# A change to a kernel

A Trainium2 kernel in raw Bass. Each change is traced through the code before it is run; then its result is given, and at the end why.

## The inputs

From the reference program:

~~~python
D_MODEL = 1024
BATCH = 1
SEQ = 256
DEPTH = 2
N_BRANCH = 4
MIX_W = D_MODEL // N_BRANCH
HEAD_DIM = 64
CONV_A_K = 31
NA_HEADS = MIX_W // HEAD_DIM
NA_ROWS = 8
NA_COLS = 16
GRID_W = 64
DIL_HEADS = MIX_W // HEAD_DIM
DIL_PAIRS = ((128, 1), (512, 4), (2048, 16))
SWA_Q_HEADS = MIX_W // HEAD_DIM
SWA_KV_HEADS = SWA_Q_HEADS // 2
SWA_WINDOW = 128
Q_BLOCK = 128
ROPE_THETA = 500000.0
ROPE_DIMS = HEAD_DIM // 4
D_FF = 2816
FFN_CONV_K = 3
EPS = 1e-6
NEG_INF = -1e30
IN_SIZES = (
    N_BRANCH * D_MODEL,
    2 * MIX_W,
    3 * NA_HEADS * HEAD_DIM,
    3 * DIL_HEADS * HEAD_DIM,
    SWA_Q_HEADS * HEAD_DIM,
    2 * SWA_KV_HEADS * HEAD_DIM,
)
N_IN = sum(IN_SIZES)
IN_SPLITS = [int(s) for s in np.cumsum(IN_SIZES)[:-1]]
CTX_LEN = 256
N_MOD = 9
D_MIX = 1024
F_GROUPS = 4
F_GROUP_DIM = 64
F_W = F_GROUPS * F_GROUP_DIM
CONV_HEADS = 4
CONV_HEAD_DIM = 64
CONV_W = CONV_HEADS * CONV_HEAD_DIM
CONV_K = 3
MLA_HEADS = 8
QK_NOPE = 64
QK_ROPE = 32
V_DIM = 64
OFF_F = 0
def setup_inputs(seed=0):
    out = dict(first_inputs(seed))
    for name, value in second_inputs(seed + 1).items():
        if name != "x":
            out[name + "_2"] = value
    return out
def setup_inputs(seed=0):
    import zlib
    import numpy as np
    out = dict(_drawn_inputs(seed))
    spreads = {}
    factors = {'g_mix': 3.826,
     'gate_b': 8.0,
     'a_conv_b': 5.487,
     'a_ln_g': 4.441,
     'a_ln_b': 8.0,
     'na_qn': 8.0,
     'na_kn': 8.0,
     'na_rpb': 3.624,
     'dil_qn': 8.0,
     'dil_kn': 8.0,
     'swa_qn': 8.0,
     'swa_kn': 8.0,
     'swa_sink': 8.0,
     'g_ffn': 2.687,
     'ffn_conv_b': 5.36,
     'ctx_2': 5.291,
     'ffn1_norm_2': 8.0,
     'mix_norm_2': 7.998,
     'q_norm_2': 64.0,
     'w_uq_2': 2.941,
     'kv_norm_2': 64.0,
     'ffn2_norm_2': 64.0,
     'final_norm_2': 8.162}
    for name, (base, spread) in spreads.items():
        noise = np.random.default_rng([zlib.crc32(name.encode()), seed]).standard_normal(out[name].shape)
        drawn = base * np.exp(spread * noise) if base else spread * noise
        out[name] = __import__('jax').numpy.asarray(drawn.astype(out[name].dtype))
    for name, factor in factors.items():
        out[name] = (out[name] * factor).astype(out[name].dtype)
    return out
~~~

## The kernel

This version passes the check below. Parts that the changes do not touch are left out, as marked.

~~~python
from contextlib import ExitStack
import numpy as np
import concourse.bass as bass
from concourse import mybir
ALU = mybir.AluOpType
ACT = mybir.ActivationFunctionType
F32 = mybir.dt.float32
F32R = mybir.dt.float32r
AX_X = mybir.AxisListType.X
P = 128
DEPTH = 2
D = 1024
DC = D // P
# ... lines 14 to 27 left out
N_MOD = 9
# ... lines 29 to 31 left out
MOD_UNITS = N_MOD * D // 256
MOD_HALF = MOD_UNITS // 2
MOD_AHEAD = 24
MOD_GROUP = MOD_UNITS // 3
MOD_TWICE = (2, 4, 6, 8)
UNIT = 2048
RAW = 4
# ... lines 39 to 41 left out
def table_arrays():
    t = {}
# ... lines 44 to 50 stand in the diff
    cos, sin, rot = np.ones((DH, SEQ)), np.zeros((DH, SEQ)), np.zeros((DH, DH))
    for i in range(8):
        cos[i] = cos[i + 8] = np.cos(ang[:, i])
        sin[i] = sin[i + 8] = np.sin(ang[:, i])
        rot[i + 8, i] = -1.0
        rot[i, i + 8] = 1.0
    t["cos1"], t["sin1"], t["rot1"] = np.tile(cos, (2, 1)), np.tile(sin, (2, 1)), np.kron(np.eye(2), rot)
    q = (np.arange(2)[None, :, None] * P + np.arange(P)[:, None, None])
    k = np.arange(SEQ)[None, None, :]
# ... lines 60 to 62 left out
    t["dil_bias"] = np.where(count > 0, 0.0, NEG).reshape(P, -1)
    t["swa_bias"] = np.where(abs(d) <= 128, 0.0, NEG).reshape(P, -1)
    w = np.arange(P)[:, None] % GRID_W
# ... lines 66 to 71 left out
    for axis, at in enumerate((pos // GRID_W, pos % GRID_W)):
        ang = (at.astype(np.float32)[None, :] * inv[:, None]).astype(np.float32).astype(np.float64)
        for half in range(2):
            r = slice(axis * 16 + half * 8, axis * 16 + half * 8 + 8)
            cos[r], sin[r] = np.cos(ang), np.sin(ang)
# ... lines 77 to 79 left out
    t["cos2"], t["sin2"], t["rot2"] = np.tile(cos, (4, 1)), np.tile(sin, (4, 1)), np.kron(np.eye(4), rot)
    a = 2 * np.pi * np.outer(np.arange(64), np.arange(64)) / 64
    t["dft_d"] = np.concatenate([np.kron(np.eye(2), np.cos(a)), np.kron(np.eye(2), np.sin(a))], 1) / 8
    a = 2 * np.pi * (np.outer(np.arange(SEQ), np.arange(SEQ)) % SEQ) / SEQ
    t["dft_c"] = (np.cos(a) / 16).reshape(2, P, SEQ).transpose(1, 0, 2).reshape(P, -1)
    t["dft_s"] = (-np.sin(a) / 16).reshape(2, P, SEQ).transpose(1, 0, 2).reshape(P, -1)
    at, where = 0, {}
    for name, v in t.items():
# ... lines 88 to 94 stand in the diff
    def __init__(self, name, n, shape, tiles, parts, split=True):
        self.name, self.n, self.shape, self.tiles, self.split = name, n, shape, tiles, split
        self.parts = [(lambda d: d, parts)] if callable(parts) else parts
        self.el = int(np.prod(shape))
        assert self.el <= UNIT
        self.s0 = self.t0 = None
        self.mods = {}
        self.loads = len(self.parts)
def plan_stream(A):
# ... lines 104 to 107 left out
    mod = [Phase(f"2.{l}.mod", MOD_UNITS, (DC, 256), 0, mod_cols(A["w_mod_2"][l]), split=False) for l in range(DEPTH)]
# ... lines 109 to 116 left out
        for name, first in (("naq", OFF_NA), ("nak", OFF_NA + 256), ("nav", OFF_NA + 512),
                            ("dilq", OFF_DIL), ("dilk", OFF_DIL + 256), ("dilv", OFF_DIL + 512)):
# ... lines 119 to 139 left out
        for name, first, width, tiles in (("q01", 1024, 256, 2), ("q2", 1280, 128, 1), ("kv", 1408, 256, 2)):
# ... lines 141 to 156 left out
    given = mod_order()
# ... lines 158 to 172 left out
        p.after = q
    ph[-1].after = None
    return ph, mod, order
def mod_order():
    given, u = {}, 0
    for l in range(DEPTH):
        for kind, k, gate in slots_block1():
# ... lines 180 to 188 left out
def mods_block2(l):
    if l == 0:
        return [[2 * k, 2 * k + 1] for k in range(MOD_AHEAD // 2)]
    return [[MOD_AHEAD + 2 * k, MOD_AHEAD + 2 * k + 1] for k in range(4)] + [[MOD_AHEAD + 8 + k] for k in range(4)]
def mods_block1(l, k):
    first = l * MOD_HALF + k + sum(1 for e in MOD_TWICE if e < k)
    return list(range(first, first + (2 if k in MOD_TWICE else 1)))
# ... lines 196 to 199 left out
def steps(eng, n, head=0):
# ... lines 201 to 214 left out
def build(nc, A, out, tables, where):
# ... lines 216 to 245 left out
    for r in rows:
        done, n = 0, r.shape[0]
# ... lines 248 to 256 left out
    with ExitStack() as ctx:
        def sem(name):
            return ctx.enter_context(nc.semaphore(name))
        def psum(name, shape):
            return ctx.enter_context(nc.psum_tensor(name, shape, F32))
        def sb_in(scope):
            return lambda name, shape, dt=F32: scope.enter_context(nc.sbuf_tensor(name, shape, dt))
        sb = sb_in(ctx)
        raw = sb("raw", [P, RAW, UNIT])
        whi = sb("whi", [P, 2, UNIT], F32R)
        wlo = sb("wlo", [P, 2, UNIT], F32R)
        x = sb("x", [P, DC, SEQ])
        sq = sb("sq", [P, 2, 512])
        root = sb("root", [P, 512])
        rstd = sb("rstd", [P, 512])
        few = sb("few", [P, 16])
# ... lines 273 to 283 stand in the diff
        peak = sb("peak", [P, 2, 2])
        npeak = sb("npeak", [P, 2, 2])
        psm = sb("psm", [P, 2, 2])
        esink = sb("esink", [P, 2, 2])
        rsum = sb("rsum", [P, 2, 2])
        sink = sb("sink", [P, DEPTH, 4])
        peak2 = sb("peak2", [P, 2, 4])
        npeak2 = sb("npeak2", [P, 2, 4])
        psm2 = sb("psm2", [P, 2, 4])
        rsum2 = sb("rsum2", [P, 2, 4])
        def tab(tile, names, name):
            first = where[names[0]][0]
            a, n = where[name]
            return tile[:, a - first:a - first + n]
# ... lines 298 to 362 left out
        stat = psum("stat", [P, 512])
        op_ = psum("op", [P, 512])
        acc, sp_, (ptp, rotp) = ([b[:, i * 512:(i + 1) * 512] for i in range(2)] for b in (acc2, sp2, turns))
# ... lines 366 to 372 stand in the diff
        def pcol_at(key, off, j, i):
            if i is None:
                return pcol(key, off + j)
            return par[:, bass.ds(i * 4 + (column[key] + off + j), 1)]
        s_raw = [sem(f"s_raw{r}") for r in range(RAW)]
# ... lines 378 to 382 left out
        s_shared = sem("s_shared")
# ... lines 384 to 432 left out
        s_cx = sem("s_cx")
        s_pad2 = sem("s_pad2")
# ... lines 435 to 442 stand in the diff
        s_f1e = sem("s_f1e")
        s_f2 = sem("s_f2")
# ... lines 445 to 507 left out
        def pairs_block2(last):
            out_ = []
            def score(h, q0, k0, n):
                r, rr = slice(DH * (h % 2), DH * (h % 2) + DH), slice(ROPE * (h % 4), ROPE * (h % 4) + ROPE)
                return [(qn[r, h // 2, q0:q0 + P], kn[r, h // 2, k0:k0 + n]),
                        (qrope[rr, h // 4, q0:q0 + P], krope[rr, k0:k0 + n])]
            for seg in range(1 if last else 2):
                for i in range(MLA_H // 2):
                    for tiles in (((0,), (1,)) if seg == 0 else ((0, 1),)):
                        q0 = seg * SEQ + P * tiles[0]
                        w = P * len(tiles)
                        out_.append(dict(
                            tiles=len(tiles),
                            scores=[[score(2 * i + e, seg * SEQ + P * t, seg * SEQ, 512 // len(tiles)) for t in tiles]
                                    for e in range(2)],
                            v=[[v2[:, 2 * seg + kt, VD * (2 * i + e):VD * (2 * i + e) + VD] for kt in range(512 // w)]
                               for e in range(2)],
                            w=w, hi=h2_hi[:, 4 + i, q0:q0 + w], lo=h2_lo[:, 4 + i, q0:q0 + w]))
            return out_
        def score_banks(b):
            return (sp2, acc2)[b % 2]
        slots1 = slots_block1()
# ... lines 530 to 535 left out
        def c2_done(l):
            return sum(2 * (1 if m == DEPTH - 1 else 2) for m in range(l + 1))
        plain_total = 8 * DEPTH + DC
        def norm_mod(l, i, nseg):
            return norm_x(nseg, None, h2_hi, h2_lo,
                          bias=lambda c, s: mods[:, l, 3 * i * DC + c, s:s + 1],
                          gain_of=lambda c, s: mod_gs[:, l, i, c, s:s + 1], split=l == DEPTH - 1 and i == 1)
# ... lines 543 to 548 left out
            return (sp_ if ring == 4 and j % 2 else acc)[(ph.t0 + ph.tiles * j + m) % 2]
        def down_bank(ph, j):
            pairs = (acc, sp_) if ph.name[0] == "1" else (sp_, acc)
            return pairs[j // 2 % 2][(ph.t0 + j) % 2]
# ... lines 553 to 559 stand in the diff
        @block.sync
        def _(sp):
            def load(ph, j, g, unit):
                dst = raw[:, g % RAW, 0:ph.el]
                dst = dst.rearrange("p (c n) -> p c n", c=ph.shape[0])
                for where_to, src in ph.parts:
                    sp.dma_start(where_to(dst), src(unit)).then_inc(s_raw[g % RAW], 16)
            def slot_free(g):
                if g < RAW:
                    return
                p, j = order[g - RAW]
                if p.split:
                    sp.wait_ge(s_lo, p.s0 + j + 1)
                else:
                    sp.wait_ge(s_modmm, mod_at(p, j) + 1)
            for ph in phases:
                head = ph.n if any(ph.mods.values()) else 0
                if head == 0 and ph.n > 2 * RAW:
                    for p, j in (order[g - RAW] for g in ph.g[0:RAW]):
                        if not p.split:
                            sp.wait_ge(s_modmm, mod_at(p, j) + 1)
                for j, i in steps(sp, ph.n, head):
                    if i is None:
                        slot_free(ph.g[j])
                        load(ph, j, ph.g[j], j)
                        for l, u in ph.mods[j]:
                            mod = mod_phases[l]
                            slot_free(mod.g[u])
                            load(mod, u, mod.g[u], u)
                    else:
                        sp.wait_ge(s_lo, sp.snap(i * 4 + (ph.s0 + j - RAW + 1)))
# ... lines 591 to 595 left out
        def _(pool):
            pool.memset(eps[:], EPS).then_inc(s_eps, 1)
            pool.memset(cond[:, :, :], 0.0).then_inc(s_condzero, 1)
            for b, p0, take, c0, c1, src in pieces[1::2]:
                pool.dma_start(prow[p0:p0 + take, b, c0:c1], src).then_inc(s_prow_odd, 16)
            for l in range(DEPTH):
                pool.dma_start(sink[:, l, :], A["swa_sink"][l:l + 1, :].broadcast_to([P, 4])).then_inc(s_sink, 16)
            pool.wait_ge(s_turned, 4 + row_turns)
            a, n = where[BLOCK1[0]][0], t1.shape[1]
            pool.dma_start(t1[:, :], tables[:, a:a + n]).then_inc(s_tab1, 16)
            for l in range(DEPTH):
                if l:
                    pool.wait_ge(s_accfree, by_name[f"1.{l}.glu"].t0)
                    a, n = where[BLOCK1[0]][0], t1.shape[1]
                    pool.dma_start(t1[:, :], tables[:, a:a + n]).then_inc(s_tab1, 16)
# ... lines 611 to 622 left out
                for j in range(1, BRANCHES):
                    for m in range(0, DC, 4):
# ... lines 625 to 627 left out
                        pool.tensor_tensor(gates[:, m:m + 4, :], gates[:, m:m + 4, :], gates[:, DC * j + m:DC * j + m + 4, :],
                                           ALU.add).then_inc(s_mix, 1)
            pool.wait_ge(s_accfree, by_name[f"1.{DEPTH - 1}.up"].t0)
            pool.dma_start(cstage[:, :, :], A["ctx_2"][0].rearrange("(t p) d -> p t d", p=P)).then_inc(s_cx, 16)
            for l in range(DEPTH):
                pool.wait_ge(s_accfree, by_name[f"2.{l}.in"].t0)
                a, n = where[BLOCK2[0]][0], t2.shape[1]
                pool.dma_start(t2[:, :], tables[:, a:a + n]).then_inc(s_tab2, 16)
# ... lines 636 to 638 left out
        def _(pe):
# ... lines 640 to 648 left out
            def norm(spec):
                if len(spec["chunks"]) == DC:
                    w_ = spec["width"]
                    pe.wait_ge(s_sum, n("sum", DC - 1))
                    if n("norm"):
                        pe.wait_ge(s_flat, n("norm"))
                    if n("mod"):
                        pe.wait_ge(s_modout, n("mod"))
                    pe.matmul(stat[:, 0:w_], spec["mat"], rstd[:, 0:w_], start=True, stop=False)
                    pe.wait_ge(s_sq, n("sq", sum(len(parts) for parts in spec["chunks"])))
# ... lines 659 to 672 left out
            def unit(name, j, i, hi, lo, width, weights, c0=0, ring=2):
# ... lines 674 to 676 left out
                for m in range(ph.tiles):
# ... lines 678 to 688 left out
                    bank = bank_of(ph, j, m, ring)[:, 0:width]
# ... lines 690 to 695 left out
            def first_units(name, hi, lo, width, fresh):
                ph = by_name[name]
                pe.wait_ge(s_accfree, ph.t0)
                for step in range(DC + LAG):
                    if step < DC:
                        pe.wait_ge(s_hl, n("hl", fresh))
                    for e, k in ((0, step), (1, step - LAG)):
# ... lines 703 to 706 left out
                        for m in range(2):
                            bank = bank_of(ph, e, m, 4)[:, 0:width]
# ... lines 709 to 715 left out
            def down(name, hi, lo, width, c0, alo0):
                ph = by_name[name]
                for j in range(DC):
# ... lines 719 to 721 left out
                    bank = down_bank(ph, j)[:, 0:width]
# ... lines 723 to 730 left out
            def values(t, hi, lo, c0, nk, tok, wcols, slot, width):
                if t >= 2:
                    pe.wait_ge(s_accfree, t - 1)
                bank = acc[t % 2][:, 0:width]
# ... lines 735 to 742 left out
            def scores(a, job):
# ... lines 744 to 746 left out
                bank = sp_[b % 2]
# ... lines 748 to 788 left out
            def pair_turn(a, job):
# ... lines 790 to 792 left out
                for e in range(2):
                    for c in range(4):
                        dst = e * 512 + ((c % 2) * 2 + c // 2 if job["tiles"] == 2 else c) * P
                        ins = pe.transpose(turns[:, dst:dst + P], pr2[:, b % 2, e, c * P:(c + 1) * P], ident)
# ... lines 797 to 806 left out
                ins.then_inc(s_o, 1)
            def mod_unit(l, u):
# ... lines 809 to 828 stand in the diff
                turn([stage[:, t, (c + e) * P:(c + e + 1) * P] for e in range(2) for t in range(2)])
            norm(norm_x(1, ("g_mix", 0), h1_hi, h1_lo))
# ... lines 831 to 834 left out
            for l in range(DEPTH):
# ... lines 836 to 851 left out
                for k in range(DC):
                    bank, cols = acc[ph.t0 % 2][:, 0:SEQ], slice(k * 256, k * 256 + P)
# ... lines 854 to 866 left out
                for kind, k, gate in slots1:
                    if kind == "prep":
                        norm(norm_heads(l, k))
                    if kind == "mean":
                        pe.wait_ge(s_conv, 2 * l + 1)
                        pe.wait_ge(s_flat, n("norm"))
                        for c in range(2):
                            ins = pe.matmul(stat[:, 0:SEQ], ones, y1[:, c, :], start=(c == 0), stop=(c == 1))
                        ins.then_inc(s_mean, 1)
                    if kind == "var":
                        norm(norm_conv(l))
                    if kind == "head" and k < 12:
# ... lines 879 to 885 left out
                    if kind == "head":
                        mine = mods_block1(l, k)
# ... lines 888 to 901 stand in the diff
                        if n("rot"):
                            pe.wait_ge(s_roped, rope_done(l, k) - 1)
                        w = 512 if k < 5 else 256
                        pe.matmul(rotp[:, 0:w], tab(t1, BLOCK1, "rot1"), head_tiles(k), start=True, stop=True).then_inc(s_rot, 1)
# ... lines 906 to 912 stand in the diff
                for j in range(BRANCHES):
                    if j == 0:
# ... lines 915 to 933 left out
            for l in range(DEPTH):
                nm = f"2.{l}."
                last = l == DEPTH - 1
# ... lines 937 to 947 left out
                T = SEQ if last else 512
# ... lines 949 to 987 left out
                pe.matmul(rotp[:, 0:SEQ], tab(t2, BLOCK2, "rot2"), krope[:, 0:SEQ], start=True, stop=True).then_inc(s_rot, 1)
# ... lines 989 to 1010 left out
                for m in range(2):
                    ins = pe.matmul(rotp[:, m * SEQ:(m + 1) * SEQ], tab(t2, BLOCK2, "rot2"), qrope[:, m, 0:SEQ],
# ... lines 1013 to 1015 left out
                pairs, mine = pairs_block2(last), mods_block2(l)
                pe.wait_ge(s_roped, rope2_done(l, 1))
                pe.wait_ge(s_f1e, 2 * n("four"))
                pe.wait_ge(s_f2lo, n("four"))
# ... lines 1020 to 1043 stand in the diff
                for j, i in steps(pe, 4):
                    unit(nm + "out", j, i, h2_hi, h2_lo, T, plain(256))
                ffn(nm + "ffn2", 1 if last else 2, norm_mod(l, 2, 1 if last else 2))
# ... lines 1047 to 1051 left out
                for c in range(0, DC, 4):
                    turn([fin[:, c + e, t * P:(t + 1) * P] for e in range(4)])
        @block.scalar
# ... lines 1055 to 1061 stand in the diff
                return act.activation(out_, in_, ACT.Copy, **kw)
            def round_next(name, j, i):
                ph = by_name[name]
                to, e = next_unit(ph, j)
                if to is None:
                    return
                s, el, slot = ph.s0 + j + 1, to.el, to.g[e] % RAW
                act.wait_ge(s_raw[slot], at(to.landed[e], 0, i, 4 * ph.loads))
# ... lines 1070 to 1081 stand in the diff
                src = (ptp, op_)[k % 2]
                w = int(np.prod(dst.shape[1:]))
# ... lines 1084 to 1086 left out
                copy(dst, src).then_inc(s_turned, 1)
# ... lines 1088 to 1092 left out
            def round_second(ph, part):
                s, slot, half = ph.s0 + 1, ph.g[1] % RAW, ph.el // 2
                cols = slice(part * half, part * half + half)
# ... lines 1096 to 1099 left out
                copy(whi[:, s % 2, cols], raw[:, slot, cols]).then_inc((s_half, s_hi)[part], 1)
# ... lines 1101 to 1148 left out
            def round_norm(spec):
                for src, lo_, w, g_, b_, hi, lo in spec["jobs"]:
# ... lines 1151 to 1155 left out
                    if b_ is None:
                        copy(hi, v).then_inc(s_hh, 1)
# ... lines 1158 to 1194 left out
            def pair_turned(a, job):
# ... lines 1196 to 1199 left out
                copy(prt2[:, b % 2, :, :], turns[:, :].rearrange("p (e k) -> p e k", e=2)).then_inc(s_pts, 1)
            def pair_hi(a, job):
                b = n("job") + a
                act.wait_ge(s_o, b + 1)
                copy(job["hi"], op_[:, 0:job["w"]]).then_inc(s_ohi, 1)
            def attend(jobs, k):
                if 0 <= k - 1 < len(jobs):
# ... lines 1207 to 1210 left out
                    copy(jobs[k - 1]["prt"][:, b % 2, :], ptp[:, :]).then_inc(s_pts, 1)
                if 0 <= k - 2 < len(jobs):
# ... lines 1213 to 1216 left out
                    copy(job["hi"], op_[job["rows"], 0:w]).then_inc(s_ohi, 1)
# ... lines 1218 to 1220 left out
            copy(whi[:, 0, 0:phases[0].el], raw[:, 0, 0:phases[0].el]).then_inc(s_hi, 1)
# ... lines 1222 to 1228 left out
            for l in range(DEPTH):
# ... lines 1230 to 1239 left out
                for q_, name in enumerate(("naq", "nak", "nav", "dilq", "dilk", "dilv", "swq", "swkv")):
                    round_next(nm + name, 0, None)
                    ph = by_name[nm + name]
                    for m in range(ph.tiles):
# ... lines 1244 to 1247 left out
                        else:
                            first = {"naq": 0, "nak": 2, "dilq": 4, "dilk": 6, "swq": 8, "swkv": 10}[name]
                            dst = qk[:, first + m, :]
                        tile_out(ph.t0 + m, dst, P if name == "swkv" and m >= 1 else SEQ).then_inc(s_accfree, 1)
                if l == 0:
                    act.wait_ge(s_condzero, 1)
                    act.wait_ge(s_turned, 4 + row_turns)
                    for s, key in enumerate(("c", "c_ctx")):
                        a = column[key]
                        act.activation(cond[:, :, s:s + 1], par[:, a:a + DC].rearrange("p (c a) -> p c a", a=1),
                                       ACT.Silu).then_inc(s_cond, 1)
                jobs = jobs_block1(l)
                for kind, k, gate in slots1:
                    if kind == "prep":
# ... lines 1262 to 1264 left out
                    if kind == "var":
                        squares(norm_conv(l), [(s_conv, 2 * l + 2)])
                        take_root(norm_conv(l))
                    if kind == "head" and k == 0:
                        act.wait_ge(s_zb, l + 1)
                        act.activation(sg_conv, y1[:, :, :], ACT.Tanh, scale=0.5).then_inc(s_zt, 1)
                    if gate is not None:
# ... lines 1272 to 1279 stand in the diff
                            t = ph.t0 + 2 * gate + m
                            act.wait_ge(s_acc, t + 1)
                            act.activation(gates[:, 2 * gate + m, :], acc[t % 2][:, 0:SEQ], ACT.Tanh, scale=0.5,
                                           bias=pcol(("gate_b", l), 2 * gate + m)).then_inc(s_accfree, 1)
                    if kind == "head" and k == 1:
                        act.wait_ge(s_ya, l + 1)
# ... lines 1286 to 1293 stand in the diff
                for c in range(2):
                    act.wait_ge(s_mix, 6 * l + 5 + c)
                    copy(h1_hi[:, 4 * c:4 * c + 4, :], gates[:, 4 * c:4 * c + 4, :], scale=0.5).then_inc(s_mixhi, 1)
# ... lines 1297 to 1302 left out
                for j, i in steps(act, FC, 2):
# ... lines 1304 to 1307 left out
                    if j >= 2:
                        act.wait_ge(s_af, at(FC * l - 1, j, i))
                        dst = a1_hi[:, j - 2, :] if i is None else a1_hi[:, bass.ds(i * 4 + (j - 2), 1), :].rearrange("p a t -> p (a t)")
                        copy(dst, af1[:, j % 2, :]).then_inc(s_ahi, 1)
# ... lines 1312 to 1318 left out
                for j in (FC, FC + 1):
                    act.wait_ge(s_af, FC * l + j - 1)
                    copy(a1_hi[:, j - 2, :], af1[:, j % 2, :]).then_inc(s_ahi, 1)
# ... lines 1322 to 1336 left out
            for l in range(DEPTH):
                nm = f"2.{l}."
                last = l == DEPTH - 1
                def ffn(name, nseg, spec, mods_ready, after, after_ph):
                    act.wait_ge(s_mod, mods_ready)
                    round_norm(spec)
                    T = nseg * SEQ
# ... lines 1344 to 1364 left out
                T = SEQ if last else 512
# ... lines 1366 to 1368 left out
                for j in range(4):
# ... lines 1370 to 1372 left out
                    for m in range(2):
                        act.wait_ge(s_acc, ph.t0 + 2 * j + m + 1)
                        bank = bank_of(ph, j, m, 4)[:, 0:T]
                        if j == 2:
                            copy(u2[:, m, 0:nseg, 1:1 + SEQ], bank.rearrange("p (s t) -> p s t", s=nseg)).then_inc(s_accfree, 1)
                        else:
                            copy((fr, cb)[j][:, m, 0:T], bank).then_inc(s_accfree, 1)
# ... lines 1380 to 1395 left out
                for seg in range(nseg):
                    f = n("four", 1)
                    for ch in range(2):
# ... lines 1399 to 1401 left out
                        copy(fab[:, ch, :, :], sp_[ch][:, :].rearrange("p (a b) -> p a b", a=2)).then_inc(s_f1e, 1)
# ... lines 1403 to 1405 left out
                    copy(h2_hi[:, 0:2, seg * SEQ:(seg + 1) * SEQ], ptp[:, :].rearrange("p (a b) -> p a b", a=2))\
# ... lines 1407 to 1413 left out
                round_next(nm + "ukv", 0, None)
                ph = by_name[nm + "ukv"]
# ... lines 1416 to 1434 stand in the diff
                        act.wait_ge(s_c2, j)
                        copy(h2_hi[:, 2 + ch, seg * SEQ:(seg + 1) * SEQ], conv_out(j)).then_inc(s_c2hi, 1)
                n("job", len(pairs))
                ns = 1 if last else 2
# ... lines 1439 to 1441 left out
                if last:
# ... lines 1443 to 1453 left out
        def _(dve):
            n = Count()
            def settle():
                dve.drain()
            def rest_next(name, j, i):
                ph = by_name[name]
                to, e = next_unit(ph, j)
# ... lines 1461 to 1481 left out
            def add_square(spec, c):
                w_ = spec["width"]
                squared = n("sq", len(spec["chunks"][c]))
                if c < DC - 1:
# ... lines 1486 to 1490 left out
                    else:
                        dve.tensor_tensor(rstd[:, 0:w_], rstd[:, 0:w_], v, ALU.add).then_inc(s_sum, 1)
                n("chunk", 1)
            def flatten(spec):
# ... lines 1495 to 1499 left out
                dve.transpose(root[:, 0:w_], stat[:, 0:w_]).then_inc(s_flat, 1)
            def scale_norm(spec, flat=False):
# ... lines 1502 to 1508 left out
                dve.transpose(rstd[:, 0:w_], inv[:, 0:w_ // 32].rearrange("p (b r) -> p b r", r=1)
                              .broadcast_to([P, w_ // 32, 32])).then_inc(s_rstd, 1)
                settle()
                late = None
                def rest(job, k):
# ... lines 1514 to 1518 left out
                    else:
                        dve.scalar_tensor_tensor(lo, v, b_, f32(hi), ALU.add, ALU.subtract).then_inc(s_hl, 1)
                for job in spec["jobs"]:
# ... lines 1522 to 1532 left out
                    late = (job, k)
# ... lines 1534 to 1587 left out
            def pair_peaks(a, job):
# ... lines 1589 to 1592 left out
                settle()
                dve.tensor_scalar(npeak2[:, b % 2, 0:seg], peak2[:, b % 2, 0:seg], -MLA_SCALE, None, ALU.mult)\
                   .then_inc(s_peak, 1)
            def pair_normalise(a, job):
# ... lines 1597 to 1600 left out
                settle()
                for i in range(seg):
                    e, t = divmod(i, job["tiles"])
                    pr = pr2[:, b % 2, e, t * w:(t + 1) * w]
                    ins = dve.tensor_scalar(pr, pr, rsum2[:, b % 2, i:i + 1], None, ALU.mult)
                ins.then_inc(s_prob, 1)
            def pair_lo(a, job):
                b = n("job") + a
                dve.wait_ge(s_ohi, b + 1)
                dve.tensor_tensor(job["lo"], op_[:, 0:job["w"]], f32(job["hi"]), ALU.subtract).then_inc(s_olo, 1)
# ... lines 1611 to 1620 stand in the diff
                settle()
                v = mods[:, l, :, :]
                for s_i in groups:
                    a = column[(("ffn1_norm_2", "mix_norm_2", "ffn2_norm_2")[s_i], l)]
                    g_ = par[:, a:a + DC].rearrange("p (c a) -> p c a", a=1).broadcast_to([P, DC, 2])
                    dve.scalar_tensor_tensor(mod_gs[:, l, s_i, :, :], v[:, (3 * s_i + 1) * DC:(3 * s_i + 2) * DC, :], 1.0, g_,
                                             ALU.add, ALU.mult)
# ... lines 1628 to 1630 left out
                settle()
            dve.wait_ge(s_hi, 1)
            dve.tensor_tensor(wlo[:, 0, 0:phases[0].el], raw[:, 0, 0:phases[0].el], f32(whi[:, 0, 0:phases[0].el]),
# ... lines 1634 to 1642 left out
            for l in range(DEPTH):
# ... lines 1644 to 1670 left out
                for h in range(4):
                    dve.wait_ge(s_flip, 4 * l + h + 1)
                    dve.tensor_tensor(rpb[:, h, :].rearrange("p (b c) -> p b c", c=GRID_W),
                                      (sp_[0], sp_[1], ptp, op_)[h][:, :].rearrange("p (b c) -> p b c", c=GRID_W),
                                      mask, ALU.add).then_inc(s_rpbm, 1)
                jobs = jobs_block1(l)
                for kind, k, gate in slots1:
                    if kind == "prep":
                        scale_norm(norm_heads(l, k))
                    if kind == "mean":
                        dve.wait_ge(s_mean, l + 1)
                        for m in range(2):
                            ins = dve.scalar_tensor_tensor(y1[:, m, :], stat[:, 0:SEQ], -1.0 / 256, y1[:, m, :],
                                                           ALU.mult, ALU.add)
                        ins.then_inc(s_conv, 1)
                    if kind == "var":
                        scale_norm(norm_conv(l))
                        settle()
                        for m in range(2):
                            ins = dve.tensor_scalar(y1[:, m, :], y1[:, m, :], pcol(("a_ln_b", l), m), None, ALU.add)
                        ins.then_inc(s_zb, 1)
                    if kind == "head" and k == 0:
                        dve.wait_ge(s_zt, l + 1)
                        dve.scalar_tensor_tensor(y1[:, :, :], sg_conv, 1.0, y1[:, :, :], ALU.add, ALU.mult).then_inc(s_ya, 1)
                    if kind == "head" and k < 12:
                        peaks(k, jobs[k], True)
                    if kind == "head":
                        attend(jobs, k)
# ... lines 1699 to 1713 stand in the diff
                        if k >= 2:
                            c_, s_ = (tab(t1, BLOCK1, w).rearrange("p (a t) -> p a t", a=1).broadcast_to([P, tiles, SEQ])
                                      for w in ("cos1", "sin1"))
                            dve.wait_ge(s_rot, n("rot", 1))
                            rt = hf[:, 0, 0:tiles * SEQ].rearrange("p (a t) -> p a t", a=tiles)
                            dve.tensor_tensor(rt, rotp[:, 0:tiles * SEQ].rearrange("p (a t) -> p a t", a=tiles), s_, ALU.mult)
                            dve.tensor_tensor(pair, pair, c_, ALU.mult)
                            settle()
                            dve.tensor_tensor(pair, pair, rt, ALU.add).then_inc(s_roped, 1)
                mod_out()
                if l == DEPTH - 1:
                    mod_finish(0, range(3))
                n("job", 12)
                ph = by_name[nm + "branch"]
                for j in range(BRANCHES):
                    rest_next(nm + "branch", j, None)
                    for m in range(DC):
# ... lines 1731 to 1733 left out
                        dve.scalar_tensor_tensor(gate, gate, 1.0, bank_of(ph, j, m, 4)[:, 0:SEQ], ALU.add, ALU.mult).then_inc(s_accfree, 1)
                for c in range(2):
                    dve.wait_ge(s_mixhi, 2 * l + c + 1)
                    s = slice(4 * c, 4 * c + 4)
# ... lines 1738 to 1741 left out
                for j in range(4):
# ... lines 1743 to 1746 left out
                    for m in range(2):
                        t = ph.t0 + 2 * j + m
                        dve.wait_ge(s_acc, t + 1)
                        dve.tensor_tensor(x[:, 2 * j + m, :], acc[t % 2][:, 0:SEQ], x[:, 2 * j + m, :], ALU.add).then_inc(s_accfree, 1)
# ... lines 1751 to 1762 left out
                for j, i in steps(dve, FC, 2):
# ... lines 1764 to 1776 left out
                    for half, dst in enumerate((cg, cu)):
                        dve.scalar_tensor_tensor(dst[:, b, 0:SEQ - 1], bank_of(ph, j, half, 4)[:, 1:SEQ], wcol(2, half, j, i),
                                                 dst[:, b, 0:SEQ - 1], ALU.mult, ALU.add).then_inc(s_accfree, 1)
# ... lines 1780 to 1785 left out
                for h in range(2):
                    ph = by_name[nm + f"down{h}"]
                    spec = norm_mod(0, 0, 2) if l == DEPTH - 1 else norm_x(1, ("g_mix", l + 1), h1_hi, h1_lo)
                    for j, i in steps(dve, DC):
# ... lines 1790 to 1793 left out
                        dve.tensor_tensor(x[:, j, :], down_bank(ph, j)[:, 0:SEQ], x[:, j, :], ALU.add).then_inc(s_accfree, 1)
# ... lines 1795 to 1797 left out
            for l in range(DEPTH):
                nm = f"2.{l}."
                last = l == DEPTH - 1
# ... lines 1801 to 1807 left out
                def ffn(name, nseg, spec, s_i, after, after_ph):
                    scale_norm(spec)
                    T = nseg * SEQ
# ... lines 1811 to 1840 left out
                T = SEQ if last else 512
# ... lines 1842 to 1873 left out
                dve.tensor_tensor(kx, kx, hf[:, 0, 0:SEQ], ALU.add).then_inc(s_roped, 1)
# ... lines 1875 to 1885 left out
                dve.tensor_tensor(qx, qx, rt, ALU.add).then_inc(s_roped, 1)
# ... lines 1887 to 1889 left out
                def conv(seg, ch):
                    k = n("c2", 1)
                    y = conv_out(k)
                    settle()
                    for tap in range(3):
# ... lines 1895 to 1898 left out
                        else:
                            dve.scalar_tensor_tensor(y, u, w, y, ALU.mult, ALU.add)
                        settle()
                    dve.tensor_tensor(y, y, cb[:, ch, seg * SEQ:(seg + 1) * SEQ], ALU.mult).then_inc(s_c2, 1)
                def conv_lo(seg, ch):
                    k = n("c2lo", 1)
                    dve.wait_ge(s_c2hi, k)
# ... lines 1906 to 1929 stand in the diff
                ns = 1 if last else 2
                spec = norm_mod(l, 2, ns)
# ... lines 1932 to 1941 left out
                if last:
# ... lines 1943 to 1951 left out
def kernel(**inputs):
# ... lines 1953 to 1960 left out
    tables, where = table_arrays()
# ... lines 1962 to 1967 left out
~~~

## The check

Each version is built for the chip and then run in the instruction-level simulator with its race detector on. The run must end, and the outputs must be finite and agree with the reference within bounds. A version can fail by a data race, a semaphore race, a deadlock, NaN or inf, wrong values, a read of memory that it has not written, or a refusal by the build. The simulator fills memory that was never written with NaN and refuses most reads of bytes that still belong to an earlier tile. The race detector takes semaphore waits and drains, with what follows from them, as order. Queue order serves between TensorE's matmuls and transposes, except in the row-tile case below; on another engine it does not order a compute instruction's write after an earlier compute instruction's read, whatever the distance. It also counts as data races, when nothing orders them, two engines on one PSUM bank and 32-partition quadrant, reads included; two matmuls from different row tiles of one tiling mode into one bank and quadrant; and two Pool instructions in which different Q7 cores both read or both write the same 16 partitions, the cores being counted from each operand's start partition. A wait on an engine's compute instruction covers its earlier compute instructions. Most reads of SBUF or PSUM bytes last written under another tensor's name are refused, padding included.

## Change 1, to the kernel above

~~~diff
--- before.py
+++ after.py
@@ -44,7 +44,6 @@
     t["ident"] = np.eye(P)
     t["ones"] = np.ones((P, P))
     t["heads"] = np.kron(np.eye(2), np.ones((DH, DH)))
-    t["cond_row"] = np.tile(np.eye(32)[:, 0:2], (4, 1))
     pos = np.arange(SEQ)
     inv = np.float32(500000.0) ** (-np.arange(0, 16, 2, dtype=np.float32) / np.float32(16))
     ang = (pos.astype(np.float32)[:, None] * inv[None, :].astype(np.float32)).astype(np.float32).astype(np.float64)
@@ -88,7 +87,7 @@
         where[name] = (at, v.shape[1])
         at += v.shape[1]
     return np.concatenate([v.astype(np.float32) for v in t.values()], 1), where
-SHARED = ("ident", "ones", "heads", "cond_row")
+SHARED = ("ident", "ones", "heads")
 BLOCK1 = ("cos1", "sin1", "rot1", "dil_count", "dil_bias", "swa_bias", "na_bias", "flip")
 BLOCK2 = ("cos2", "sin2", "rot2", "dft_d", "dft_c", "dft_s")
 class Phase:
@@ -273,11 +272,11 @@
         inv = sb("inv", [P, 16])
         hf = sb("hf", [P, 2, 512])
         par = sb("par", [P, row_blocks * P])
-        shared = sb("shared", [P, 3 * P + 2])
+        shared = sb("shared", [P, 3 * P])
         eps = sb("eps", [P, 1])
         warm = sb("warm", [P, 1])
         cond = sb("cond", [P, DC, 32])
-        mod_row = sb("mod_row", [P, 2, 256])
+        mod_t = sb("mod_t", [P, 64])
         mods = sb("mods", [P, DEPTH, N_MOD * DC, 2])
         mod_gs = sb("mod_gs", [P, DEPTH, 3, DC, 2])
         mod_gates = sb("mod_gates", [P, DEPTH, 3, DC, 2])
@@ -366,7 +365,6 @@
         ident = tab(shared, SHARED, "ident")
         ones = tab(shared, SHARED, "ones")
         heads = tab(shared, SHARED, "heads")
-        cond_row = tab(shared, SHARED, "cond_row")
         def pcol(key, c=0):
             a = column[key]
             return par[:, a + c:a + c + 1]
@@ -435,8 +433,6 @@
         s_condzero = sem("s_condzero")
         s_cond = sem("s_cond")
         s_modmm = sem("s_modmm")
-        s_modrow = sem("s_modrow")
-        s_modt = sem("s_modt")
         s_modout = sem("s_modout")
         s_mod = sem("s_mod")
         s_f1 = sem("s_f1")
@@ -553,7 +549,7 @@
         def next_unit(ph, j):
             return (ph, j + 1) if j + 1 < ph.n else (ph.after, 0)
         def mod_bank(u):
-            return (stat, rotp)[u % 2] if u < MOD_UNITS else stat
+            return stat[:, u % 8 * 64:u % 8 * 64 + 64]
         def mod_at(p, u):
             return mod_phases.index(p) * MOD_UNITS + u
         block = ctx.enter_context(nc.Block())
@@ -809,20 +805,14 @@
                 k = n("mod", 1) - 1
                 g = mod_phases[l].g[u]
                 pe.wait_ge(s_raw[g % RAW], mod_phases[l].landed[u])
-                if k >= 2:
-                    pe.wait_ge(s_modout, k - 1 if k < MOD_UNITS else k)
+                if k >= 8:
+                    pe.wait_ge(s_modout, k - 7)
                 for c in range(DC):
-                    r = slice(32 * (c % 4), 32 * (c % 4) + 32)
-                    ins = pe.matmul(mod_bank(k)[r, 0:256], cond[:, c, :], raw[:, g % RAW, c * 256:(c + 1) * 256],
-                                    start=(c < 4), stop=(c >= 4))
+                    w = raw[:, g % RAW, c * 256:(c + 1) * 256].rearrange("p (m q i) -> p m q i", m=2, q=4)
+                    for q in range(4):
+                        ins = pe.matmul(mod_bank(k)[32 * q:32 * q + 32, :].rearrange("p (m i) -> p m i", m=2),
+                                        cond[:, c, :], w[:, :, q, :], start=(c == 0), stop=(c == DC - 1))
                 ins.then_inc(s_modmm, 1)
-            def mod_turn():
-                k = n("modt", 1) - 1
-                pe.wait_ge(s_modrow, k + 1)
-                for m in range(2):
-                    ins = pe.matmul(mod_bank(k)[:, 256 + 2 * m:258 + 2 * m], mod_row[:, k % 2, m * P:(m + 1) * P],
-                                    cond_row, start=True, stop=True)
-                ins.then_inc(s_modt, 1)
             pe.wait_ge(s_shared, 16)
             pe.wait_ge(s_x, 16)
             for c in range(0, DC, 2):
@@ -888,14 +878,11 @@
                         if k == 0:
                             pe.wait_ge(s_cond, 2)
                             pe.wait_ge(s_flat, n("norm"))
-                        else:
-                            mod_turn()
                         mod_unit(0, mine[0])
                     if gate is not None:
                         unit(nm + "gates", gate, None, h1_hi, h1_lo, SEQ, plain(256))
                     if kind == "head":
                         for u in mine[1:]:
-                            mod_turn()
                             mod_unit(0, u)
                     if kind == "prep" and k >= 2:
                         pe.wait_ge(s_plain, n("plain", 1) + 2)
@@ -906,7 +893,6 @@
                         n("rot", 1)
                     if kind == "head":
                         attend(jobs, k)
-                mod_turn()
                 n("job", 12)
                 n("plain", 4)
                 ph = by_name[nm + "branch"]
@@ -1020,24 +1006,18 @@
                 pe.wait_ge(s_flat, n("norm"))
                 pe.wait_ge(s_accfree, by_name[nm + "ukv"].t0 + 8)
                 pair_scores(0, pairs[0])
-                late = False
                 for k in range(len(pairs) + 2):
                     here = mine[k] if k < len(pairs) else []
-                    if late:
-                        mod_turn()
                     if k + 1 < len(pairs):
                         pair_scores(k + 1, pairs[k + 1])
                     if here:
                         mod_unit(1, here[0])
                     if 0 <= k - 2 < len(pairs):
                         pair_weigh(k - 2, pairs[k - 2])
-                    if len(here) == 2:
-                        mod_turn()
                     if 0 <= k - 1 < len(pairs):
                         pair_turn(k - 1, pairs[k - 1])
                     if len(here) == 2:
                         mod_unit(1, here[1])
-                    late = bool(here)
                 n("job", len(pairs))
                 pe.wait_ge(s_olo, n("job"))
                 pe.wait_ge(s_c2lo, c2_done(l))
@@ -1055,7 +1035,7 @@
         def _(act):
             n = Count()
             act.dma_start(stage[:, :, :], A["x"][0].rearrange("(t p) d -> p t d", p=P)).then_inc(s_x, 16)
-            act.dma_start(shared[:, :], tables[:, 0:3 * P + 2]).then_inc(s_shared, 16)
+            act.dma_start(shared[:, :], tables[:, 0:3 * P]).then_inc(s_shared, 16)
             for b, p0, take, c0, c1, src in pieces[0::2]:
                 act.dma_start(prow[p0:p0 + take, b, c0:c1], src).then_inc(s_prow, 16)
             def copy(out_, in_, **kw):
@@ -1070,12 +1050,6 @@
                 if s >= 2:
                     act.wait_ge(s_acc, at(ph.t0, j, i, ph.tiles))
                 copy(whi[:, s % 2, 0:el], raw[:, slot, 0:el]).then_inc(s_hi, 1)
-            def mod_rows():
-                k = n("mod", 1) - 1
-                act.wait_ge(s_modmm, k + 1)
-                if k >= 2:
-                    act.wait_ge(s_modt, k - 1)
-                copy(mod_row[:, k % 2, :], mod_bank(k)[:, 0:256]).then_inc(s_modrow, 1)
             def turned(dst):
                 k = n("turn", 1)
                 act.wait_ge(s_turn, k)
@@ -1272,8 +1246,6 @@
                         round_next(nm + "gates", gate, None)
                     if kind == "head" and k < 12:
                         exps(k, jobs[k], True)
-                    if kind == "head":
-                        mod_rows()
                     if gate is not None:
                         ph = by_name[nm + "gates"]
                         for m in range(2):
@@ -1286,8 +1258,6 @@
                         copy(br_hi[:, 0:2, :], y1[:, :, :], scale=0.5).then_inc(s_yhi, 1)
                     if kind == "head":
                         attend(jobs, k)
-                        for u in mods_block1(l, k)[1:]:
-                            mod_rows()
                 n("job", 12)
                 for j in range(BRANCHES):
                     round_next(nm + "branch", j, None)
@@ -1416,19 +1386,14 @@
                 for m in range(8):
                     tile_out(ph.t0 + m, kn[:, m, :] if m < 4 else v2[:, m - 4, :], 512).then_inc(s_accfree, 1)
                 convs = [(seg, ch) for seg in range(nseg) for ch in range(2)]
-                pairs, mine = pairs_block2(last), mods_block2(l)
+                pairs = pairs_block2(last)
                 for k in range(len(pairs) + 2):
-                    here = mine[k] if k < len(pairs) else []
                     if k < len(pairs):
                         pair_exps(k, pairs[k])
-                    if here:
-                        mod_rows()
                     if 0 <= k - 2 < len(pairs):
                         pair_hi(k - 2, pairs[k - 2])
                     if 0 <= k - 1 < len(pairs):
                         pair_turned(k - 1, pairs[k - 1])
-                    if len(here) == 2:
-                        mod_rows()
                     if 0 <= k - 1 < len(convs):
                         seg, ch = convs[k - 1]
                         j = n("c2", 1)
@@ -1611,10 +1576,13 @@
             def mod_out():
                 k = n("mod", 1) - 1
                 l, u = divmod(k, MOD_UNITS)
-                dve.wait_ge(s_modt, k + 1)
+                dve.wait_ge(s_modmm, k + 1)
                 first = column[("b_mod_2", l)] + 2 * u
+                settle()
+                dve.transpose(mod_t[:, :], mod_bank(k))
+                settle()
                 dve.tensor_tensor(mods[:, l, 2 * u:2 * u + 2, :],
-                                  mod_bank(k)[:, 256:260].rearrange("p (m s) -> p m s", m=2),
+                                  mod_t[:, :].rearrange("p (m s) -> p m s", m=2)[:, :, 0:2],
                                   par[:, first:first + 2].rearrange("p (m a) -> p m a", a=1).broadcast_to([P, 2, 2]),
                                   ALU.add).then_inc(s_modout, 1)
             def mod_finish(l, groups):
@@ -1699,15 +1667,14 @@
                     if gate is not None:
                         rest_next(nm + "gates", gate, None)
                     if kind == "head" and k >= 1:
-                        mod_out()
+                        for u in mods_block1(l, k - 1):
+                            mod_out()
                     if kind == "head" and k == 1:
                         dve.wait_ge(s_yhi, l + 1)
                         dve.scalar_tensor_tensor(br_lo[:, 0:2, :], y1[:, :, :], 0.5, f32(br_hi[:, 0:2, :]),
                                                  ALU.mult, ALU.subtract).then_inc(s_ylo, 1)
                     if kind == "head":
                         attend_rest(jobs, k)
-                        for u in mods_block1(l, k)[1:]:
-                            mod_out()
                     if kind == "prep":
                         tiles = 2 if k < 5 else 1
                         pair = qk[:, 2 * k:2 * k + tiles, :]
@@ -1906,24 +1873,20 @@
                     c = slice(seg * SEQ, (seg + 1) * SEQ)
                     dve.tensor_tensor(h2_lo[:, 2 + ch, c], conv_out(k), f32(h2_hi[:, 2 + ch, c]), ALU.subtract).then_inc(s_c2lo, 1)
                 pairs, mine = pairs_block2(last), mods_block2(l)
-                late = False
                 for k in range(len(pairs) + 2):
-                    here = mine[k] if k < len(pairs) else []
                     if k < len(pairs):
                         pair_peaks(k, pairs[k])
-                    if late:
-                        mod_out()
                     if 0 <= k - 1 < len(pairs):
                         pair_normalise(k - 1, pairs[k - 1])
                     if 0 <= k - 2 < len(pairs):
                         pair_lo(k - 2, pairs[k - 2])
-                    if len(here) == 2:
-                        mod_out()
+                    if 0 <= k - 1 < len(mine):
+                        for u in mine[k - 1]:
+                            mod_out()
                     if 0 <= k - 2 < len(convs):
                         conv_lo(*convs[k - 2])
                     if 0 <= k - 1 < len(convs):
                         conv(*convs[k - 1])
-                    late = bool(here)
                 mod_finish(1, range(2) if l == 0 else (2,))
                 n("job", len(pairs))
                 ph = by_name[nm + "out"]
~~~

### Trace

Step 1. The hunks in order.
- Tables: `cond_row` leaves the table and `SHARED`; later offsets in `where` shift by 2.
- SBUF: `shared` shrinks to `3 * P`; `mod_row` becomes `mod_t` [128, 64]; the name `cond_row` goes.
- Semaphores `s_modrow` and `s_modt` go.
- `mod_bank(u)` becomes one of eight 64-column slices of `stat` and no longer uses `rotp`.
- PE `mod_unit`: waits `s_modout >= k - 7` from k = 8; four matmuls per chunk, one per quadrant. `mod_turn` and its calls go.
- ACT: shorter `shared` load; `mod_rows` and its calls go.
- DVE `mod_out`: waits `s_modmm`, transposes the slice into `mod_t`, adds the bias.
- DVE block 1: `mod_out` for the units of head k - 1; block 2: for `mine[k - 1]`.

Step 2. Tables. `shared` holds 384 columns, the load reads `tables[:, 0:3 * P]`, and ident, ones and heads are 128 each. `t1` and `t2` load from `where[...]`, so the shift is carried along. Consistent.

Step 3. Values. For unit u, chunk c: `w[:, :, q, :]` is weight column m·128 + q·32 + i. The output at partition 32q + s, column m·32 + i sums `cond[:, c, s]` times that column over eight chunks, `start` at c = 0. `cond` is zeroed by Pool and columns 0:2 are set under `s_cond`. The Trainium skill, VectorE: DVE Perf Modes, says the DVE transpose works on independent 32×32 blocks, so `mod_t[32q + i, m·32 + s]` holds feature m·128 + 32q + i for condition s. `[:, :, 0:2]` then matches `mods[:, l, 2u + m, s]`. Each quadrant gets its own `start`, and no other group in `stat` is open between c = 0 and c = 7. All 64 columns by 128 partitions are written before the transpose, and `mod_t` is written before the add, with `settle()` on both sides. The arithmetic holds.

Step 4. Counts. `MOD_HALF` is 18. `mods_block1(0, k)`: head 0 → [0], head 1 → [1], head 2 → [2, 3], head 3 → [4], head 4 → [5, 6]. With four doubled heads, 18 units need 14 heads, k = 0 to 13; head 13 → [17]. DVE takes heads 0 to 12 in the loop (17 units) and the trailing `mod_out()` takes unit 17. In block 2, l = 0 has 12 pairs and 12 entries; the last layer has 8 pairs and 8 entries; `mine[k - 1]` covers k = 1 to len(mine). Both engines count 72, so no wait is left without its increment.

Step 5. The bank. `stat = psum("stat", [P, 512])` is 2 KiB per partition, exactly one bank, so all eight slices share it on all four quadrants. The Trainium skill, PSUM — Partial Sum Buffer, says two engines on one bank and quadrant collide even on disjoint columns, and that guarding must go by bank, not address. The old code alternated `stat` and `rotp` and waited for `s_modout` on the previous user of the same bank. The new wait `s_modout >= k - 7` only covers the unit eight back, the same columns. Is the PE write of unit k + 1 ordered with the DVE transpose of unit k by some other wait?

Step 6. Block 1 by hand, l = 0. PE at head k: scores (lines left out), `mod_unit` of `mine[0]`, gates unit, `mod_unit` of `mine[1:]`, `attend`. DVE at head k: `peaks`, `attend`, `rest_next`, then `mod_out` for head k - 1.
- Head 0: PE writes unit 0, columns 0:64, `s_modmm` = 1.
- Head 1: PE writes unit 1, columns 64:128. Its waits are `s_raw` only, since 1 < 8. DVE at its own head 1 runs `dve.wait_ge(s_modmm, 1)` and `dve.transpose(mod_t[:, :], mod_bank(0))`, columns 0:64 of the same bank.

Write before read? DVE's waits ahead of the transpose are `peaks(1)`, which depends on scores that PE issues before `mod_unit`, and `attend(jobs, 1)`, whose body is left out. For DVE to be behind unit 1 it would have to wait on unit 1's own `s_modmm` or on a PE increment that comes after it, such as the gates unit of head 1 or PE's `attend` at head 1. `rest_next` follows ACT's `round_next`, whose wait is `s_acc >= ph.t0 + j·tiles`, the tiles of units before j, finished at an earlier slot. That does not reach unit 1.

Read before write? PE would need a DVE increment after the transpose, and `mod_unit` has none for k < 8. On the printed lines, neither order is set.

Step 7. A doubled head. At head 2 PE writes unit 2, then the gates unit, then unit 3 (columns 192:256), while DVE at head 2 reads unit 1. Unit 3 is followed on PE only by `attend` of head 2. At head 4, units 5 and 6 are written while DVE reads unit 4. At unit 9 the wait is `s_modout >= 2`, which is far behind the read of unit 8. The gap repeats every head.

Step 8. Block 2. PE at trip k: `pair_scores(k + 1)`, unit `here[0]`, `pair_weigh(k - 2)`, `pair_turn(k - 1)`, unit `here[1]`. DVE at trip k: `pair_peaks`, `pair_normalise(k - 1)`, `pair_lo(k - 2)`, then the transposes of `mine[k - 1]`. For k ≥ 2 `pair_lo` waits `s_ohi`, which follows `s_o` from `pair_weigh`, so `here[0]` is ahead of the reads. `here[1]` comes after `pair_turn(k - 1)`; the last printed DVE product that this could depend on is `s_prob`, raised before the transposes. So at k = 1, l = 0, the write of unit 36 + 3 = 39 (39 % 8 = 7, columns 448:512, wait `s_modout >= 32`) can overlap the reads of units 36 and 37 (columns 256:384). The same conflict stands here with fully printed loops.

Step 9. Removed waits. `mod_turn` tied PE to ACT through `s_modrow`, and `mod_out` was tied to PE through `s_modt`; both are gone. The norm's use of `stat` is still closed by `pe.wait_ge(s_modout, n("mod"))`, which DVE meets with its trailing `mod_out` calls. `slot_free` still waits `s_modmm`, raised on the last matmul, which covers the reads of `raw`.

Step 10. Operands. The outputs start at partitions 0, 32, 64 and 96 with K = 128, so they are column tiles of one row tile, as before. The DVE transpose from PSUM to SBUF in fp32 has one PSUM input. The three-dimensional matmul operands are new; no printed rule forbids them, and a build refusal is only a small possibility.

Step 11. Weighing. Values, counts and initialisation close. The TensorE write of unit k + 1 into `stat` and the VectorE transpose of unit k out of `stat` share a bank and every quadrant with no printed order between them, starting at head 1 of layer 0 and again in block 2. The run is expected to fail there as a data race, a PSUM bank conflict.

Verdict before the run: it fails with a data race (chance of passing: 6 in 100).

### Result

The version failed with a data race.

~~~text
PsumBankConflict: PSUM bank conflict (core 0): DVE READ(stat) and the earlier PE WRITE(stat) both use PSUM bank 6, partitions 0-31, and nothing orders them: the earlier instruction is PE instruction #854 and engine DVE is only synchronized with PE instructions through #823.
Prior Instruction I-2503 :  PE Matmult out=[dt.float32@stat_set+64:[[512, 32], [1, 64]]] in=[dt.float32@raw_set+5888:[[8192, 128], [128, 2], [1, 32]], dt.float32@cond_set+224:[[256, 128], [1, 32]]] start_tensor_calc=False stop_tensor_calc=True tile_size=(128, 32) tile_position=(0, 0) 
Current Instruction I-21506 : DVE StreamTranspose out=[dt.float32@mod_t_set:[[64, 128], [1, 64]]] in=[dt.float32@stat_set:[[512, 128], [1, 64]]] 
~~~

## Trying a fix

Steps 5 and 6 found it: PE #854 writes unit 1 at `stat` column 64 while DVE transposes unit 0 at `stat+0`, PSUM bank 6. A repair must order reads by bank: alternate `rotp`, wait accordingly, and drain units before prep writes or a block 2 successor.

~~~diff
--- before.py
+++ after.py
@@ -550,5 +550,5 @@
             return (ph, j + 1) if j + 1 < ph.n else (ph.after, 0)
         def mod_bank(u):
-            return stat[:, u % 8 * 64:u % 8 * 64 + 64]
+            return ((stat, rotp)[u % 2] if u < MOD_UNITS else stat)[:, 0:64]
         def mod_at(p, u):
             return mod_phases.index(p) * MOD_UNITS + u
@@ -806,6 +806,6 @@
                 g = mod_phases[l].g[u]
                 pe.wait_ge(s_raw[g % RAW], mod_phases[l].landed[u])
-                if k >= 8:
-                    pe.wait_ge(s_modout, k - 7)
+                if k >= 2:
+                    pe.wait_ge(s_modout, k - 1 if k < MOD_UNITS else k)
                 for c in range(DC):
                     w = raw[:, g % RAW, c * 256:(c + 1) * 256].rearrange("p (m q i) -> p m q i", m=2, q=4)
@@ -857,4 +857,6 @@
                 for kind, k, gate in slots1:
                     if kind == "prep":
+                        if n("mod"):
+                            pe.wait_ge(s_modout, n("mod"))
                         norm(norm_heads(l, k))
                     if kind == "mean":
@@ -878,5 +880,7 @@
                         if k == 0:
                             pe.wait_ge(s_cond, 2)
-                            pe.wait_ge(s_flat, n("norm"))
+                        pe.wait_ge(s_flat, n("norm"))
+                        if n("rot"):
+                            pe.wait_ge(s_roped, n("rot"))
                         mod_unit(0, mine[0])
                     if gate is not None:
@@ -1667,7 +1671,4 @@
                     if gate is not None:
                         rest_next(nm + "gates", gate, None)
-                    if kind == "head" and k >= 1:
-                        for u in mods_block1(l, k - 1):
-                            mod_out()
                     if kind == "head" and k == 1:
                         dve.wait_ge(s_yhi, l + 1)
@@ -1676,4 +1677,6 @@
                     if kind == "head":
                         attend_rest(jobs, k)
+                        for u in mods_block1(l, k):
+                            mod_out()
                     if kind == "prep":
                         tiles = 2 if k < 5 else 1
@@ -1688,5 +1691,4 @@
                             settle()
                             dve.tensor_tensor(pair, pair, rt, ALU.add).then_inc(s_roped, 1)
-                mod_out()
                 if l == DEPTH - 1:
                     mod_finish(0, range(3))
@@ -1874,18 +1876,22 @@
                     dve.tensor_tensor(h2_lo[:, 2 + ch, c], conv_out(k), f32(h2_hi[:, 2 + ch, c]), ALU.subtract).then_inc(s_c2lo, 1)
                 pairs, mine = pairs_block2(last), mods_block2(l)
+                late = False
                 for k in range(len(pairs) + 2):
+                    here = mine[k] if k < len(pairs) else []
                     if k < len(pairs):
                         pair_peaks(k, pairs[k])
+                    if late:
+                        mod_out()
                     if 0 <= k - 1 < len(pairs):
                         pair_normalise(k - 1, pairs[k - 1])
                     if 0 <= k - 2 < len(pairs):
                         pair_lo(k - 2, pairs[k - 2])
-                    if 0 <= k - 1 < len(mine):
-                        for u in mine[k - 1]:
-                            mod_out()
+                    if len(here) == 2:
+                        mod_out()
                     if 0 <= k - 2 < len(convs):
                         conv_lo(*convs[k - 2])
                     if 0 <= k - 1 < len(convs):
                         conv(*convs[k - 1])
+                    late = bool(here)
                 mod_finish(1, range(2) if l == 0 else (2,))
                 n("job", len(pairs))
~~~

Adjacent block 1 units use different banks, and each waits for its bank's last read. Draining within each head keeps preparations from overwriting units; the added waits order norm and rotary users. Block 2 has one bank but drains the first unit before the second, as the passing kernel did. Totals stay 72. The chief risks are ordering formerly supplied by `s_modrow` through ACT in left-out code, and a deadlock from the new waits. Chance of passing: 77 in 100.

The patched version passed the check.

The pass confirms the patch as a whole; no hunk was tested alone, and it was not run on a chip. Bank choice and waits cure the fault, giving up the eight-slice ring. The waits before `prep`, on `s_flat` and on `s_roped` rest on left-out slot order and bodies, and may order more than needed. From unit 2 on, `s_modout` covers the last unit read from the same bank; units 0 and 1 have no earlier unit there. Alternating `rotp` is one way and is not required: in block 2 `stat` alone serves, with each unit waiting for the one before. The drain within each head does not by itself hold PE back from a preparation. In layer 1 the `s_modout` wait in the norms ahead of the preparations does that already, and the wait before `prep` repeats it.

## Why change 1 failed

The deciding rule is in the Trainium skill, PSUM — Partial Sum Buffer: two engines on one bank and quadrant collide even on disjoint columns. In block 1 the kernel before the change was protected by `(stat, rotp)[u % 2]` and the wait `s_modout >= k - 1`, in block 2 by `s_modout >= k`. On a chip, by that page, an overlap in time raises `PSUM_COLLISION` and can corrupt the read (not run).

The trace in hindsight. Steps 5 and 6 decided it, at head 1. Step 6 rested on left-out bodies (`peaks`, DVE `attend`, `rest_next`); the message settles that none of them orders DVE after that write of unit 1. Step 10's doubt is settled: the build took the three-dimensional matmul operands. Step 9 leans on a wait printed inside `if len(spec["chunks"]) == DC:`; it covers the `prep` norms of layer 1 too, since PE passes it in the norms ahead of them. Step 8 assumed that `pair_turn` waits on `s_prob`, a left-out line; its overlap of unit 39 with the reads of 36 and 37 was not reported by a run. In the patched version unit 39 waits for `s_modout >= 39`, after both reads.

To carry over. When a change packs ring slots as column slices of one PSUM tensor, compute which bank each slice lies in. Check that the TensorE write of the next slot and the VectorE read of the previous one are in different banks, in different quadrants, or ordered by waits, since a wait on the same columns alone does not cover the bank.
